# A change to a kernel

A Trainium2 kernel in raw Bass. Each change is traced through the code before it is run; then its result is given, and at the end why.

## The inputs

From the reference program:

~~~python
D_MODEL = 1024
BATCH = 1
SEQ = 128
DEPTH = 1
DEC_BATCH = 1
DEC_SEQ = 512
PAST_LEN = 128
GRID_W = 64
HEAD_DIM = 64
N_HEADS_A = D_MODEL // 2 // HEAD_DIM
N_KV_A = N_HEADS_A // 4
N_HEADS_B = D_MODEL // 2 // HEAD_DIM
N_KV_B = N_HEADS_B // 4
Q_A_W = N_HEADS_A * HEAD_DIM
KV_A_W = N_KV_A * HEAD_DIM
Q_B_W = N_HEADS_B * HEAD_DIM
KV_B_W = N_KV_B * HEAD_DIM
IN_W = Q_A_W + 2 * KV_A_W + Q_B_W + 2 * KV_B_W
MIX_W = Q_A_W + Q_B_W
BLOCK = 128
WINDOW = 128
ROPE_THETA = 10000.0
N_EXPERTS = 16
CAPACITY_FACTOR = 2
D_FF_EXPERT = D_MODEL
N_MOD = 6
EPS = 1e-6
NEG_INF = -1e30
kernel_name = 'hybrid_dit_prefix_gqa_swa_ec_moe_step'
_drawn_inputs = setup_inputs
def setup_inputs(seed: int = 0) -> dict:
    key = jax.random.key(seed)
    ks = jax.random.split(key, 24)
    f32 = jnp.float32
    def nrm(k, shape, scale=1.0):
        return jax.random.normal(k, shape, f32) * scale
    def gain(k, shape):
        return 1.0 + 0.05 * jax.random.normal(k, shape, f32)
    return {
        'x_prompt': nrm(ks[0], (BATCH, SEQ, D_MODEL)),
        'x_sample': nrm(ks[1], (DEC_BATCH, DEC_SEQ, D_MODEL)),
        'cache_a_k': nrm(ks[2], (DEC_BATCH, DEPTH, PAST_LEN, N_KV_A, HEAD_DIM)),
        'cache_a_v': nrm(ks[3], (DEC_BATCH, DEPTH, PAST_LEN, N_KV_A, HEAD_DIM)),
        'cache_b_k': nrm(ks[4], (DEC_BATCH, DEPTH, PAST_LEN, N_KV_B, HEAD_DIM)),
        'cache_b_v': nrm(ks[5], (DEC_BATCH, DEPTH, PAST_LEN, N_KV_B, HEAD_DIM)),
        'c': nrm(ks[6], (DEC_BATCH, D_MODEL)),
        'c_ctx': nrm(ks[7], (D_MODEL,)),
        'w_ada': nrm(ks[8], (DEPTH, D_MODEL, N_MOD * D_MODEL), 0.5 * D_MODEL ** -0.5),
        'b_ada': nrm(ks[9], (DEPTH, N_MOD * D_MODEL), 0.02),
        'g_pre_attn': gain(ks[10], (DEPTH, D_MODEL)),
        'w_in': nrm(ks[11], (DEPTH, D_MODEL, IN_W), D_MODEL ** -0.5),
        'g_qa': gain(ks[12], (DEPTH, HEAD_DIM)),
        'g_ka': gain(ks[13], (DEPTH, HEAD_DIM)),
        'sink_b': nrm(ks[14], (DEPTH, N_HEADS_B), 0.5),
        'w_out': nrm(ks[15], (DEPTH, MIX_W, D_MODEL), MIX_W ** -0.5),
        'g_post_attn': gain(ks[16], (DEPTH, D_MODEL)),
        'g_pre_ffn': gain(ks[17], (DEPTH, D_MODEL)),
        'w_router': nrm(ks[18], (DEPTH, D_MODEL, N_EXPERTS), D_MODEL ** -0.5),
        'w_gate': nrm(ks[19], (DEPTH, N_EXPERTS, D_MODEL, D_FF_EXPERT), D_MODEL ** -0.5),
        'w_up': nrm(ks[20], (DEPTH, N_EXPERTS, D_MODEL, D_FF_EXPERT), D_MODEL ** -0.5),
        'w_down': nrm(ks[21], (DEPTH, N_EXPERTS, D_FF_EXPERT, D_MODEL), D_FF_EXPERT ** -0.5),
        'g_post_ffn': gain(ks[22], (DEPTH, D_MODEL)),
    }
def setup_inputs(seed=0):
    import zlib
    import numpy as np
    out = dict(_drawn_inputs(seed))
    spreads = {}
    factors = {'g_qa': 3.173, 'sink_b': 8.0, 'g_post_ffn': 4.092}
    for name, (base, spread) in spreads.items():
        noise = np.random.default_rng([zlib.crc32(name.encode()), seed]).standard_normal(out[name].shape)
        drawn = base * np.exp(spread * noise) if base else spread * noise
        out[name] = jnp.asarray(drawn.astype(out[name].dtype))
    for name, factor in factors.items():
        out[name] = (out[name] * factor).astype(out[name].dtype)
    return out
~~~

## The kernel

This version passes the check below. Parts that the changes do not touch are left out, as marked.

~~~python
# ... lines 1 to 3 stand in the diff
from concourse import mybir
F32 = mybir.dt.float32
F32R = mybir.dt.float32r
I32 = mybir.dt.int32
U32 = mybir.dt.uint32
ALU = mybir.AluOpType
ACT = mybir.ActivationFunctionType
AX = mybir.AxisListType
P = 128
D = 1024
KC = D // P
CTX = 128
LAT = 512
TILES = (CTX + LAT) // P
LT = LAT // P
TOK = CTX + LAT
# ... lines 20 to 22 left out
E = 16
CAP_L = 2 * LAT // E
CAP_C = 2 * CTX // E
CPAD = 32
HALF = D // 2
QUART = D // 4
N_MOD = 6
EPS = 1e-6
# ... lines 31 to 37 stand in the diff
         + [("ada", 4, 1), ("ada", 5, 0), ("ada", 5, 1)] + [("wout", 0, h) for h in (0, 1)])
# ... lines 39 to 46 left out
HEAD_UNITS = ([(0, h + i, t) for h, t in A_PAIRS for i in (0, 1)]
              + [(1, h, t) for t in OUT_ORDER for h in range(HEADS)])
A_UNITS = TILES * HEADS
# ... lines 50 to 55 left out
KEY_AT = {-1: 2 * P, 0: 0, 1: P, 2: 3 * P, 3: 4 * P}
# ... lines 57 to 66 left out
    first, n = KEY_AT[value_blocks(g, t)[0]], key_count(g, t)
# ... lines 68 to 70 left out
def build(nc, A, out):
    ctx = ExitStack()
    with ctx:
        def sb(name, n, dt=F32):
            return ctx.enter_context(nc.sbuf_tensor(name, [P, n], dt))
# ... lines 76 to 79 left out
        def sem(name):
            return ctx.enter_context(nc.semaphore(name))
        def dram(name, shape):
            return nc.dram_tensor(name, shape, F32, kind="Internal").ap()
        ring_offset = next_offset()
        ring = sb("ring", SLOTS * UNIT)
        reg1 = sb("reg1", KC * TOK)
        qt_offset = next_offset() + 4 * KC * TOK
        reg2_qt = sb("reg2_qt", KC * TOK + 2 * PAIRS * TOK)
        reg2, qt = reg2_qt[:, 0:KC * TOK], reg2_qt[:, KC * TOK:]
# ... lines 90 to 98 stand in the diff
        gpre = sb("gpre", 2 * KC)
        colmod = sb("colmod", 4 * 2 * KC)
# ... lines 101 to 108 left out
        mhalf = sb("mhalf", 16)
        held = small[:, 110:111]
# ... lines 111 to 118 left out
        xn = reg2.rearrange("p (t d) -> p t d", t=TILES)
# ... lines 120 to 134 left out
        q_a, k_a = sb_over("q_a", HEADS * TOK, qt_offset), sb_over("k_a", 4 * (TOK + CTX), kt_offset)
        q_b = sb_over("q_b", HEADS * TOK, ring_offset)
# ... lines 137 to 143 stand in the diff
        ss1, ms1, rs1 = small[:, 0:5], small[:, 5:10], small[:, 10:15]
# ... lines 145 to 158 left out
        idxf_l, idxf_c = kt[0:E, 1184:1184 + CAP_L], kt[0:E, 1248:1248 + CAP_C]
        vals_b, idxu_b = kt[0:E, 832:832 + CAP_L], kt[0:E, 896:896 + CAP_L].bitcast(U32)
# ... lines 161 to 188 stand in the diff
            return ps[:, FIRST_BANKS[i] if i < TILES else i % 2, :]
# ... lines 190 to 227 left out
        cond_in, early_in, keys_in, consts_in = sem("cond_in"), sem("early_in"), sem("keys_in"), sem("consts_in")
# ... lines 229 to 235 stand in the diff
        x_squared, x_mean, x_rstd, x_normed = sem("x_squared"), sem("x_mean"), sem("x_rstd"), sem("x_normed")
# ... lines 237 to 246 left out
        probs_turned, pT_ready, pv_done, attn_ready = (sem("probs_turned"), sem("pT_ready"), sem("pv_done"),
                                                      sem("attn_ready"))
        gate_gained, gate_cast, gate_ready = sem("gate_gained"), sem("gate_cast"), sem("gate_ready")
# ... lines 250 to 256 left out
        aff_c_turned, which_set, lists_c_ready, lists_c_turned = (sem("aff_c_turned"), sem("which_set"),
                                                                  sem("lists_c_ready"), sem("lists_c_turned"))
        x1_ready, x1_squared, x1_mean, x1_rstd = sem("x1_ready"), sem("x1_squared"), sem("x1_mean"), sem("x1_rstd")
        xn_ready, x1_turned, h2_ready, router_done = (sem("xn_ready"), sem("x1_turned"), sem("h2_ready"),
                                                      sem("router_done"))
        rows_stored, rows_c_stored = sem("rows_stored"), sem("rows_c_stored")
        xc_turned, xc_ready, gate_c = sem("xc_turned"), sem("xc_ready"), sem("gate_c")
        rows_c_ready = sem("rows_c_ready")
        logits_ready, logits_exp, aff_ready, aff_turned = (sem("logits_ready"), sem("logits_exp"),
# ... lines 266 to 273 stand in the diff
        up_c, silu_done = sem("up_c"), sem("silu_done")
        act_l_ready, act_l_turned = sem("act_l_ready"), sem("act_l_turned")
        act_c_ready, act_c_turned = sem("act_c_ready"), sem("act_c_turned")
        actT_l_ready, actT_c_ready, y_ready = sem("actT_l_ready"), sem("actT_c_ready"), sem("y_ready")
        sum_in = [sem(f"sum_in{t}") for t in range(TILES)]
        f_squared, f_mean, f_rstd = sem("f_squared"), sem("f_mean"), sem("f_rstd")
        numbered, last_rows, put_on_ready = sem("numbered"), sem("last_rows"), sem("put_on_ready")
        down_c, y_copied_l, y_copied_c = sem("down_c"), sem("y_copied_l"), sem("y_copied_c")
        put_on, f_added, f_gated, f_ready = sem("put_on"), sem("f_added"), sem("f_gated"), sem("f_ready")
        stored = sem("stored")
        dve_step, held_ops = sem("dve_step"), sem("held_ops")
# ... lines 285 to 290 left out
        def _(sp):
# ... lines 292 to 397 left out
            sp.wait_ge(added_l, 16 * E)
# ... lines 399 to 406 stand in the diff
                dst = out[0][0] if t == 0 else out[1][0, (t - 1) * P:t * P]
# ... lines 408 to 410 left out
        def _(pe):
# ... lines 412 to 610 left out
            n_units = len(HEAD_UNITS)
            def cast_gate(n, r):
                cond, half = divmod(r, 2)
                k = 4 * n + r
                if n == 0:
                    bank = 2 + r % 2
                    if r == 0:
# ... lines 618 to 628 stand in the diff
                    row = 32 * (2 * half + q) + cond
                    last = pe.matmul(ps[:, bank, q * QUART:(q + 1) * QUART],
# ... lines 631 to 722 left out
# ... lines 723 to 729 stand in the diff
# ... lines 730 to 732 left out
            def turn_lists():
                pe.wait_ge(lists_ready, 1)
                for a in (0, 1):
# ... lines 736 to 751 stand in the diff
                if odd:
                    pe.wait_ge(slot_in[SLOTS + half], pair * 16 + 16)
                else:
                    pe.wait_ge(slot_in[half], pair * 16 + 16 * (LOADS[half] + 1))
            def product_l(s, o, x):
                w = ring_slot(s).rearrange("p (c n) -> p c n", c=4)
                hf = s % 2
# ... lines 759 to 765 stand in the diff
            def product_c(s, o, x):
                w = ring_slot(s).rearrange("p (c n) -> p c n", c=4)
                hf = s % 2
# ... lines 769 to 805 stand in the diff
                                        ident[:, :])
                last.then_inc(act_c_turned, 1)
                pe.wait_ge(act_l_ready, e + 1)
# ... lines 809 to 895 stand in the diff
# ... lines 896 to 911 left out
        def _(act):
# ... lines 913 to 956 left out
            def high_part(k):
                act.wait_ge(qk_turned, k + 1)
# ... lines 959 to 965 stand in the diff
            for i in range(3 * TILES):
                s, t = divmod(i, TILES)
# ... lines 968 to 1005 left out
            def copy_gate(n, r):
                cond, half = divmod(r, 2)
# ... lines 1008 to 1014 stand in the diff
# ... lines 1015 to 1037 left out
            def copy_x1(o, half):
                t = OUT_ORDER[o]
                act.wait_ge(x1_turned, 2 * o + half + 1)
                act.activation(h2T[:, 4 * half:4 * half + 4, t * P:(t + 1) * P],
                               out_at(o)[:, half, :].rearrange("p (c n) -> p c n", c=4), ACT.Copy).then_inc(h2_ready, 1)
# ... lines 1043 to 1047 left out
            def normalise_x1(o):
                t = OUT_ORDER[o]
                act.wait_ge(x1_rstd, o + 1)
                act.activation(xn[:, t, :], xr[:, t, :], ACT.Identity, scale=rs2[:, t:t + 1]).then_inc(xn_ready, 1)
            def store_rows(o):
# ... lines 1053 to 1063 stand in the diff
                k = u // 2
# ... lines 1065 to 1067 left out
                act.activation(pT[:, k % 2, u % 2, 0:n], two[2][:, 0:n], ACT.Copy).then_inc(pT_ready, 1)
# ... lines 1069 to 1097 left out
            square_x1_half(1)
# ... lines 1099 to 1109 stand in the diff
                act.activation(s_c, ps[:, 2, 0:QUART], ACT.Silu).then_inc(silu_done, 1)
            def silu_l(e):
                act.wait_ge(gate_b, e + 1)
                act.activation(s_l, ps[:, 0, :], ACT.Silu).then_inc(silu_done, 1)
            def copy_turned_c(e):
                act.wait_ge(act_c_turned, e + 1)
                act.activation(aT_c.rearrange("p j q s -> p (j q s)"), ps[:, 4, QUART:], ACT.Copy).then_inc(actT_c_ready, 1)
            def copy_turned_l(e):
                act.wait_ge(act_l_turned, e + 1)
                act.activation(aT_l.rearrange("p j h s -> p (j h s)"), ps[:, 7, :], ACT.Copy).then_inc(actT_l_ready, 1)
# ... lines 1120 to 1130 left out
            modulate_c(1)
            copy_turned_c(0)
# ... lines 1133 to 1139 stand in the diff
            copy_turned_c(E - 1)
            copy_turned_l(E - 1)
            act.wait_ge(added_l, 16 * E)
            act.wait_ge(added_c, 16 * E)
            act.wait_ge(down_c, 1)
            act.activation(y_c, ps[:, 4, 0:QUART], ACT.Copy).then_inc(y_copied_c, 1)
# ... lines 1146 to 1162 left out
        def _(dve):
            chain = [0]
            def link(ins):
                ins.then_inc(dve_step, 1)
                chain[0] += 1
                dve.wait_ge(dve_step, chain[0])
# ... lines 1169 to 1460 left out
            link(dve.tensor_copy(affs_c[0], ps[0:E, 1, 0:CTX]))
# ... lines 1462 to 1471 stand in the diff
            select_a(0, 4)
            logits_of(3)
            select_a(4, 5)
# ... lines 1475 to 1480 stand in the diff
            gate_half(1)
# ... lines 1482 to 1495 left out
            link(dve.tensor_tensor(from_a, vals_l, back_vals, ALU.is_ge))
            link(dve.scalar_tensor_tensor(idxf_l, idxf_l, -2.0 * P, back_idx, ALU.add, ALU.subtract))
# ... lines 1498 to 1527 stand in the diff
                dve.wait_ge(silu_done, e * 2 + 2)
                dve.wait_ge(up_b, e + 1)
                dve.tensor_tensor(a_l, s_l, ps[:, 1, :], ALU.mult).then_inc(act_l_ready, 1)
            def activations(e):
                dve.wait_ge(up_c, e + 1)
                dve.wait_ge(silu_done, e * 2 + 2)
                activations_c()
                activations_l(e)
            def weigh(e):
# ... lines 1537 to 1568 stand in the diff
# ... lines 1569 to 1606 left out
        def _(pool):
            pool.memset(zeros, 0.0).then_inc(zeros_set, 1)
            pool.wait_ge(mhalf_set, 1)
            def root(dst, mean, n, ready, done, count):
                pool.wait_ge(ready, count)
                pool.tensor_tensor(dst, mean, mhalf[:, 0:n], ALU.pow).then_inc(done, 1)
# ... lines 1613 to 1615 left out
# ... lines 1616 to 1639 stand in the diff
                pool.wait_ge(ready, counts[1])
                pool.tensor_tensor(dst, mean, mhalf[:, 0:1], ALU.pow).then_inc(done, 1)
# ... lines 1642 to 1645 left out
            def last_root(ss, ms, rs, squared, done, ready):
                t = OUT_ORDER[TILES - 1]
                pool.wait_ge(squared, TILES + 1)
                pool.tensor_tensor(ms[:, t + 1:t + 2], ss[:, t:t + 1], ss[:, t + 1:t + 2], ALU.add).then_inc(ready, 1)
                pool.wait_ge(ready, TILES)
# ... lines 1651 to 1723 stand in the diff
# ... lines 1724 to 1731 left out
    half = DH // 4
# ... lines 1733 to 1764 left out
~~~

## The check

Each version is built for the chip and then run in the instruction-level simulator with its race detector on. The run must end, and the outputs must be finite and agree with the reference within bounds. A version can fail by a data race, a semaphore race, a deadlock, NaN or inf, wrong values, a read of memory that it has not written, or a refusal by the build. The simulator fills memory that was never written with NaN and refuses most reads of bytes that still belong to an earlier tile. The race detector takes semaphore waits and drains, with what follows from them, as order. Queue order serves between TensorE's matmuls and transposes, except in the row-tile case below; on another engine it does not order a compute instruction's write after an earlier compute instruction's read, whatever the distance. It also counts as data races, when nothing orders them, two engines on one PSUM bank and 32-partition quadrant, reads included; two matmuls from different row tiles of one tiling mode into one bank and quadrant; and two Pool instructions in which different Q7 cores both read or both write the same 16 partitions, the cores being counted from each operand's start partition. A wait on an engine's compute instruction covers its earlier compute instructions. Most reads of SBUF or PSUM bytes last written under another tensor's name are refused, padding included.

## Change 1, to the kernel above

~~~diff
--- before.py
+++ after.py
@@ -1,3 +1,4 @@
+import itertools
 from contextlib import ExitStack
 import numpy as np
 import concourse.bass as bass
@@ -31,7 +32,7 @@
 SLOTS = 6
 UNIT = 4096
 NEG = -1e30
-CTX_ROWS = 4 * CTX + 4 * (CPAD - CAP_C)
+GROUP = E // 2
 MOD_HALVES = [(m, a) for a in (0, 1) for m in (0, 1)]
 UNITS = ([("half", 0, 0), ("half", 1, 0), ("win", 0, 0), ("half", 0, 1), ("half", 1, 1), ("win", 1, 0)]
          + [("ada", m, h) for m in (2, 3) for h in (0, 1)] + [("ada", 4, 0), ("win", 2, 0)]
@@ -90,9 +91,8 @@
         reg3 = sb("reg3", KC * TOK)
         kt_offset = next_offset()
         kt = sb("kt", 2 * 2 * (TOK + CTX))
-        v_lat = sb("v_lat", LT * 256)
-        kv_ctx = sb("kv_ctx", 512)
-        cache = sb("cache", 4 * P)
+        values_in = sb("values_in", LT * 256 + 512 + 4 * P + CAP_C)
+        v_lat, kv_ctx, cache = values_in[:, 0:1024], values_in[:, 1024:1536], values_in[:, 1536:2048]
         ident = sb("ident", P)
         mod = sb("mod", N_MOD * QUART)
         gpost = sb("gpost", 2 * QUART)
@@ -137,7 +137,7 @@
         k_b = sb_over("k_b", 4 * (TOK + CTX), ring_offset + 4 * HEADS * TOK)
         qT = [v[:, :].rearrange("p (h n) -> p h n", h=HEADS) for v in (q_a, q_b)]
         kT = [v[:, :].rearrange("p (b n) -> p b n", b=4) for v in (k_a, k_b)]
-        vl = v_lat[:, :].rearrange("p (t n) -> p t n", t=LT)
+        vl = v_lat.rearrange("p (t n) -> p t n", t=LT)
         gate_rows = qt[:, 3072:3072 + 2 * D].rearrange("p (c n) -> p c n", c=2)
         cmod = colmod[:, :].rearrange("p (m c k) -> p m c k", m=4, c=2)
         modq = mod[:, :].rearrange("p (m n) -> p m n", m=N_MOD)
@@ -161,28 +161,28 @@
         back_vals, back_idx, from_a = kt[0:E, 960:960 + CAP_L], kt[0:E, 160:160 + CAP_L], kt[0:E, 512:512 + CAP_L]
         lists = kt[0:E, 1280:1280 + 4 * P].rearrange("e (a r) -> e a r", a=4)
         which_l = kt[0:E, 1884:1884 + P].rearrange("e (h r) -> e h r", h=2)
-        which_c = kt[0:E, 512:512 + 4 * CAP_C].rearrange("e (q r) -> e q r", q=4)
+        apart_c = kt[0:E, 256:256 + 2 * P].rearrange("e (f r) -> e f r", f=E)
         row_l = kt[:, 1800:1800 + E + 2].bitcast(I32)
         row_c = kt[:, 1820:1820 + E + 2].bitcast(I32)
         g_l, g_c = kt[:, 1840:1840 + E], kt[:, 1856:1856 + E]
-        get_l, get_c = kt[:, 1872:1873].bitcast(I32), kt[:, 1873:1874].bitcast(I32)
-        put_l, put_c = kt[:, 1874:1875].bitcast(I32), kt[:, 1875:1876].bitcast(I32)
-        xg_c, xg_l = reg1[:, 0:256], reg1[:, 1792:2304]
-        xT_l = [v.rearrange("p (j h s) -> p j h s", j=4, h=2) for v in (reg1[:, 2304:2816], kt[:, 2048:2560])]
-        xT_c = [v.rearrange("p (j q s) -> p j q s", j=2, q=4) for v in (reg1[:, 256:512], kt[:, 2560:2816])]
-        s_c, s_l = reg1[:, 640:896], reg1[:, 2816:3328]
-        a_c, a_l = reg1[:, 896:1152], reg1[:, 3328:3840]
-        aT_c = reg1[:, 1280:1536].rearrange("p (j q s) -> p j q s", j=2, q=4)
-        aT_l = reg1[:, 3840:4352].rearrange("p (j h s) -> p j h s", j=4, h=2)
-        y_c, y_l = reg1[:, 1536:1792], reg1[:, 4352:4864]
+        get_l, get_c = kt[:, 2012:2020].bitcast(I32), kt[:, 1876:1878].bitcast(I32)
+        xg_c, xg_l = mod[:, 0:D], reg1[:, 0:D]
+        xT_l = [v.rearrange("p (c n) -> p c n", c=KC) for v in (reg1[:, 1024:2048], kt[:, 2048:3072])]
+        xT_c = values_in[:, 0:2 * D].rearrange("p (g c n) -> p g c n", g=2, c=KC)
+        s_l, a_l = reg1[:, 2048:2560], reg1[:, 2560:3072]
+        aT_l = reg1[:, 3072:3584].rearrange("p (j h s) -> p j h s", j=4, h=2)
+        s_c, a_c = reg1[:, 3584:3840], reg1[:, 3840:4096]
+        aT_c = reg1[:, 4096:4352].rearrange("p (j q s) -> p j q s", j=2, q=4)
+        y_l, y_c = reg1[:, 4352:4864], reg1[:, 4864:5120]
+        put_l, put_c = mod[0:CAP_L, 0:D], kt[0:CAP_C, 0:D]
         squares = ring[:, 2 * D:2 * UNIT].rearrange("p (t d) -> p t d", d=D)
-        number_l, number_c = ring[:, 0:LAT], ring[:, LAT:TOK]
+        number = ring[:, 0:LAT]
         put_on_l, put_on_c = ring[:, D:D + LAT], ring[:, D + LAT:D + TOK]
         last_row_l, last_row_c = kt[:, 1880:1881], kt[:, 1881:1882]
         gated = ring[:, 2 * UNIT:2 * UNIT + TILES * D].rearrange("p (t d) -> p t d", t=TILES)
         zeros = qt[:, 0:QUART]
-        rows_l, rows_c = dram("rows_l", [2 * LAT, HALF]), dram("rows_c", [CTX_ROWS, QUART])
-        sum_l, sum_c = dram("sum_l", [2 * LAT, HALF]), dram("sum_c", [CTX_ROWS, QUART])
+        rows_l, rows_c = dram("rows_l", [LAT, D]), dram("rows_c", [CTX, D])
+        sum_l, sum_c = dram("sum_l", [LAT, D]), dram("sum_c", [CTX, D])
         ps = ctx.enter_context(nc.psum_tensor("ps", [P, 8, 512], F32))
         flat = ps[:, :, :].rearrange("p b n -> p (b n)")
         def projected(i):
@@ -229,7 +229,7 @@
         win0_in = [sem("win0_in0"), sem("win0_in1")]
         x_loaded = [sem(f"x_loaded{t}") for t in range(TILES)]
         slot_in = [sem(f"slot_in{s}") for s in range(SLOTS + 2)]
-        zeros_set, pad_cleared = sem("zeros_set"), sem("pad_cleared")
+        zeros_set = sem("zeros_set")
         mhalf_set = sem("mhalf_set")
         doubled_ready = sem("doubled_ready")
         silu_cleared, silu_ready = sem("silu_cleared"), sem("silu_ready")
@@ -266,8 +266,8 @@
                                                            sem("aff_ready"), sem("aff_turned"))
         lists_ready, lists_turned, rows_ready = sem("lists_ready"), sem("lists_turned"), sem("rows_ready")
         pad_set = sem("pad_set")
-        get_copied, gathered_l, gathered_c = sem("get_copied"), sem("gathered_l"), sem("gathered_c")
-        put_copied, added_l, added_c = sem("put_copied"), sem("added_l"), sem("added_c")
+        gathered_l, gathered_c, added_l, added_c = (sem("gathered_l"), sem("gathered_c"), sem("added_l"),
+                                                    sem("added_c"))
         xe_turned, xe_scaled, xe_ready = sem("xe_turned"), sem("xe_scaled"), sem("xe_ready")
         gate_a, gate_b, up_a, up_b, down_a, down_b = (sem(n) for n in (
             "gate_a", "gate_b", "up_a", "up_b", "down_a", "down_b"))
@@ -399,8 +399,7 @@
             sp.wait_ge(added_c, 16 * E)
             sp.wait_ge(gate_b, E)
             for t in range(TILES):
-                src = (sum_c[0:4 * CTX].rearrange("(p q) n -> p (q n)", q=4) if t == 0 else
-                       sum_l[2 * (t - 1) * P:2 * t * P].rearrange("(p q) n -> p (q n)", q=2))
+                src = sum_c if t == 0 else sum_l[(t - 1) * P:t * P]
                 sp.dma_start(total[:, t, :], src).then_inc(sum_in[t], 16)
             for t in range(TILES):
                 sp.wait_ge(f_ready, t + 1)
@@ -618,11 +617,11 @@
                         pe.wait_ge(gate_gained, 1)
                         pe.wait_ge(exp_done, A_UNITS)
                 else:
-                    bank = 4 + r % 2
+                    bank = 1 + 2 * (r % 2)
                     if r == 0:
                         pe.wait_ge(gate_gained, 2)
-                        pe.wait_ge(pT_ready, n_units)
-                        pe.wait_ge(h2_ready, 2 * TILES - 2)
+                        pe.wait_ge(h2_ready, 2 * TILES)
+                        pe.wait_ge(rows_c_ready, 3)
                 if r >= 2:
                     pe.wait_ge(gate_ready, k - 1)
                 for q in (0, 1):
@@ -723,7 +722,10 @@
             project_out(4, KC + 4, 2 * KC)
             pe.wait_ge(lists_c_ready, 1)
             for a in (2, 3):
-                last = pe.transpose(ps[:, 1, a * E:(a + 1) * E], lists[:, a, :], ident[0:E, 0:E])
+                pe.transpose(ps[:, 1, a * E:(a + 1) * E], lists[:, a, :], ident[0:E, 0:E])
+            for g in (0, 1):
+                last = pe.matmul(ps[:, 1, 4 * E + g:4 * E + g + 1], apart_c[:, g * GROUP:(g + 1) * GROUP, :],
+                                 mhalf[0:E, 0:1], start=True, stop=True)
             last.then_inc(lists_c_turned, 1)
             turn_x1(4, 0)
             turn_x1(4, 1)
@@ -736,16 +738,17 @@
                     last = pe.transpose(ps[:, 0, a * E:(a + 1) * E], lists[:, a, :], ident[0:E, 0:E])
                 last.then_inc(lists_turned, 1)
             G, U, GC, Y, YC, TX, TC, TA = (ps[:, b, :] for b in range(8))
-            def turn_rows_c(n):
-                pe.wait_ge(gathered_c, n * 16 + 16)
-                for j in range(2):
-                    last = pe.transpose(TC[:, j * P:(j + 1) * P], xg_c[:, j * P:(j + 1) * P], ident[:, :])
-                return last
-            def turn_rows_l(n):
-                pe.wait_ge(gathered_l, n * 16 + 16)
-                for j in range(4):
-                    last = pe.transpose(TX[:, j * P:(j + 1) * P], xg_l[:, j * P:(j + 1) * P], ident[:, :])
-                last.then_inc(xe_turned, 1)
+            def turn_rows_c(g):
+                pe.wait_ge(gathered_c, g * 16 + 16)
+                for c in range(KC):
+                    last = pe.transpose(ps[:, 5 + c // 4, c % 4 * P:(c % 4 + 1) * P], xg_c[:, c * P:(c + 1) * P], ident[:, :])
+                last.then_inc(xc_turned, 1)
+            def turn_rows_l(pair):
+                pe.wait_ge(gathered_l, pair * 16 + 16)
+                for c in range(KC):
+                    last = pe.transpose(ps[:, 5 + c // 4, c % 4 * P:(c % 4 + 1) * P], xg_l[:, c * P:(c + 1) * P], ident[:, :])
+                    if c % 4 == 3:
+                        last.then_inc(xe_turned, 1)
             def weight_in(s, e):
                 pe.wait_ge(slot_in[s], e * 16 + 16 * (LOADS[s] + 1))
             def gate_in(half, pair, odd):
@@ -759,7 +762,7 @@
                 for j in range(4):
                     for n in (0, 1):
                         for r in (0, 32):
-                            last = pe.matmul(o[64 * n + r:64 * n + r + 32, :], x[:, j, hf, r:r + 32],
+                            last = pe.matmul(o[64 * n + r:64 * n + r + 32, :], x(4 * hf + j, r),
                                              w[:, j, n * HALF:(n + 1) * HALF],
                                              start=(hf == 0 and j == 0), stop=(hf == 1 and j == 3))
                 return last
@@ -769,37 +772,45 @@
                 for j in range(4):
                     c = 4 * hf + j
                     for q in range(4):
-                        last = pe.matmul(o[32 * q:32 * q + 32, :], x[:, c % 2, c // 2, :],
+                        last = pe.matmul(o[32 * q:32 * q + 32, :], x(c),
                                          w[:, j, q * QUART:(q + 1) * QUART], start=(c == 0), stop=(c == KC - 1))
                 return last
-            def gate_l(pair, odd, half):
-                gate_in(half, pair, odd)
-                product_l(SLOTS * odd + half, G, xT_l[odd]).then_inc((gate_a, gate_b)[half], 1)
-            def gate_product(pair, odd, half):
-                gate_in(half, pair, odd)
-                product_c(SLOTS * odd + half, GC[:, 0:QUART], xT_c[odd])
-                gate_l(pair, odd, half)
+            def rows_of(e):
+                return lambda c, r: xT_l[e // 2 % 2][:, c, e % 2 * CAP_L + r:e % 2 * CAP_L + r + 32]
+            def context_of(e):
+                first = e // GROUP * D + e % GROUP * CAP_C
+                return lambda c: values_in[:, first + c * P:first + c * P + 32]
+            acts_l = lambda c, r: aT_l[:, c % 4, c // 4, r:r + 32]
+            acts_c = lambda c: aT_c[:, c % 2, c // 2, :]
+            def gate_l(e, half):
+                gate_in(half, e // 2, e % 2)
+                pe.wait_ge(xe_ready, e // 2 * 2 + 1 + half)
+                product_l(SLOTS * (e % 2) + half, G, rows_of(e)).then_inc((gate_a, gate_b)[half], 1)
+            def gate_product(e, half):
+                gate_in(half, e // 2, e % 2)
+                product_c(SLOTS * (e % 2) + half, GC[:, 0:QUART], context_of(e))
+                gate_l(e, half)
             def last_context():
                 pe.wait_ge(put_on_ready, 1)
                 pe.wait_ge(y_copied_c, 1)
                 pe.wait_ge(silu_done, 2 * E)
                 pe.wait_ge(actT_l_ready, E)
                 for q in range(4):
-                    last = pe.matmul(ps[:, (0, 1, 2, 5)[q], 0:QUART], put_on_c[32 * q:32 * q + 32, :],
-                                     y_c[32 * q:32 * q + 32, :], start=True, stop=True)
+                    last = pe.matmul(ps[:, (0, 1, 2, 5)[q], 0:QUART], put_on_c[32 * q:32 * q + CAP_C, :],
+                                     y_c[32 * q:32 * q + CAP_C, :], start=True, stop=True)
                 last.then_inc(put_on, 1)
-            def expert(e, odd, following, ahead=True, final=False):
+            def expert(e):
+                final = e == E - 1
                 weight_in(2, e)
                 pe.wait_ge(silu_done, e * 2 + 2)
-                product_c(2, GC[:, QUART:], xT_c[odd])
-                product_l(2, U, xT_l[odd]).then_inc(up_a, 1)
+                product_c(2, GC[:, QUART:], context_of(e))
+                product_l(2, U, rows_of(e)).then_inc(up_a, 1)
                 weight_in(3, e)
-                product_c(3, GC[:, QUART:], xT_c[odd]).then_inc(up_c, 1)
-                product_l(3, U, xT_l[odd]).then_inc(up_b, 1)
+                product_c(3, GC[:, QUART:], context_of(e)).then_inc(up_c, 1)
+                product_l(3, U, rows_of(e)).then_inc(up_b, 1)
                 pe.wait_ge(act_c_ready, e + 1)
-                if following:
-                    pe.wait_ge(xe_ready, e + 2)
-                    gate_product(*following, 0)
+                if not final:
+                    gate_product(e + 1, 0)
                 pe.wait_ge(y_ready, e + 1)
                 for j in range(2):
                     last = pe.transpose(YC[:, QUART + j * P:QUART + (j + 1) * P], a_c[:, j * P:(j + 1) * P],
@@ -809,87 +820,78 @@
                 for j in range(4):
                     last = pe.transpose(TA[:, j * P:(j + 1) * P], a_l[:, j * P:(j + 1) * P], ident[:, :])
                 last.then_inc(act_l_turned, 1)
-                if ahead:
+                if e % 2 == 0 and e + 2 < E:
                     pe.wait_ge(xe_ready, e + 2)
-                    turn_rows_c(e + 2)
-                    turn_rows_l(e + 2)
-                if following:
-                    gate_product(*following, 1)
+                    turn_rows_l(e // 2 + 1)
+                if not final:
+                    gate_product(e + 1, 1)
                 weight_in(4, e)
                 pe.wait_ge(actT_c_ready, e + 1)
-                product_c(4, YC[:, 0:QUART], aT_c)
+                product_c(4, YC[:, 0:QUART], acts_c)
                 if final:
                     weight_in(5, e)
-                    product_c(5, YC[:, 0:QUART], aT_c).then_inc(down_c, 1)
+                    product_c(5, YC[:, 0:QUART], acts_c).then_inc(down_c, 1)
                     pe.wait_ge(actT_l_ready, e + 1)
-                    product_l(4, Y, aT_l).then_inc(down_a, 1)
+                    product_l(4, Y, acts_l).then_inc(down_a, 1)
                     last_context()
-                    product_l(5, Y, aT_l).then_inc(down_b, 1)
+                    product_l(5, Y, acts_l).then_inc(down_b, 1)
                     return
                 pe.wait_ge(actT_l_ready, e + 1)
-                product_l(4, Y, aT_l).then_inc(down_a, 1)
+                product_l(4, Y, acts_l).then_inc(down_a, 1)
                 weight_in(5, e)
-                product_c(5, YC[:, 0:QUART], aT_c)
-                product_l(5, Y, aT_l).then_inc(down_b, 1)
+                product_c(5, YC[:, 0:QUART], acts_c)
+                product_l(5, Y, acts_l).then_inc(down_b, 1)
             pe.wait_ge(logits_ready, TILES)
-            turn_rows_c(0).then_inc(xc_turned, 1)
+            turn_rows_c(0)
             for r in (0, 1):
                 cast_gate(1, r)
             pe.wait_ge(xc_ready, 1)
             for half in (0, 1):
                 gate_in(half, 0, 0)
-                last = product_c(half, GC[:, 0:QUART], xT_c[0])
+                last = product_c(half, GC[:, 0:QUART], context_of(0))
             last.then_inc(gate_c, 1)
             for r in (2, 3):
                 cast_gate(1, r)
-            turn_rows_c(1).then_inc(xc_turned, 1)
+            turn_rows_c(1)
             pe.wait_ge(silu_done, 1)
             weight_in(2, 0)
-            product_c(2, GC[:, QUART:], xT_c[0])
+            product_c(2, GC[:, QUART:], context_of(0))
             weight_in(3, 0)
-            product_c(3, GC[:, QUART:], xT_c[0])
-            pe.wait_ge(xc_ready, 2)
+            product_c(3, GC[:, QUART:], context_of(0))
             gate_in(0, 0, 1)
-            product_c(SLOTS, GC[:, 0:QUART], xT_c[1])
+            product_c(SLOTS, GC[:, 0:QUART], context_of(1))
             turn_lists()
             gate_in(1, 0, 1)
-            product_c(SLOTS + 1, GC[:, 0:QUART], xT_c[1]).then_inc(up_c, 1)
-            pe.wait_ge(gate_ready, 8)
+            product_c(SLOTS + 1, GC[:, 0:QUART], context_of(1)).then_inc(up_c, 1)
             pe.wait_ge(act_c_ready, 1)
             for j in range(2):
                 last = pe.transpose(YC[:, QUART + j * P:QUART + (j + 1) * P], a_c[:, j * P:(j + 1) * P], ident[:, :])
             last.then_inc(act_c_turned, 1)
             weight_in(4, 0)
             pe.wait_ge(actT_c_ready, 1)
-            product_c(4, YC[:, 0:QUART], aT_c)
+            product_c(4, YC[:, 0:QUART], acts_c)
+            pe.wait_ge(xc_ready, 2)
             turn_rows_l(0)
             weight_in(5, 0)
-            product_c(5, YC[:, 0:QUART], aT_c)
-            pe.wait_ge(xe_ready, 1)
-            gate_l(0, 0, 0)
-            turn_rows_l(1)
-            gate_l(0, 0, 1)
-            product_l(2, U, xT_l[0]).then_inc(up_a, 1)
-            product_l(3, U, xT_l[0]).then_inc(up_b, 1)
+            product_c(5, YC[:, 0:QUART], acts_c)
+            pe.wait_ge(gate_ready, 8)
+            gate_l(0, 0)
+            gate_l(0, 1)
+            product_l(2, U, rows_of(0)).then_inc(up_a, 1)
+            product_l(3, U, rows_of(0)).then_inc(up_b, 1)
             pe.wait_ge(silu_done, 2)
-            pe.wait_ge(xe_ready, 2)
-            gate_l(0, 1, 0)
+            gate_l(1, 0)
             pe.wait_ge(act_l_ready, 1)
             for j in range(4):
                 last = pe.transpose(TA[:, j * P:(j + 1) * P], a_l[:, j * P:(j + 1) * P], ident[:, :])
             last.then_inc(act_l_turned, 1)
-            turn_rows_c(2)
-            turn_rows_l(2)
-            gate_l(0, 1, 1)
+            turn_rows_l(1)
+            gate_l(1, 1)
             pe.wait_ge(actT_l_ready, 1)
-            product_l(4, Y, aT_l).then_inc(down_a, 1)
-            product_l(5, Y, aT_l).then_inc(down_b, 1)
-            expert(1, 1, (1, 0))
-            for pair in range(1, E // 2 - 1):
-                expert(pair * 2, 0, (pair, 1))
-                expert(pair * 2 + 1, 1, (pair + 1, 0))
-            expert(E - 2, 0, (E // 2 - 1, 1), ahead=False)
-            expert(E - 1, 1, None, ahead=False, final=True)
+            product_l(4, Y, acts_l).then_inc(down_a, 1)
+            product_l(5, Y, acts_l).then_inc(down_b, 1)
+            for e in range(1, E):
+                expert(e)
             def total_onto(t, n):
                 pe.wait_ge(sum_in[t], 16)
                 pe.matmul(sums_at(t)[:, n, :], ident[:, :], total[:, t, n * HALF:(n + 1) * HALF], start=True, stop=False)
@@ -959,7 +961,6 @@
                 if k == TILES + 1:
                     act.wait_ge(added_l, 16)
                     act.wait_ge(added_c, 16)
-                    act.wait_ge(pad_cleared, 16)
                 for src, high, low in parts_of(k):
                     last = act.activation(high, src, ACT.Copy)
                 last.then_inc(qkT_act, 1)
@@ -1008,7 +1009,7 @@
                 act.wait_ge(gate_cast, 4 * n + r + 1)
                 if n:
                     act.wait_ge(x1_ready, TILES + 1)
-                bank = (4 + r % 2) if n else (2 + r % 2)
+                bank = (1 + 2 * (r % 2)) if n else (2 + r % 2)
                 act.activation(gate_rows[:, cond, half * HALF:(half + 1) * HALF], ps[:, bank, :],
                                ACT.Copy).then_inc(gate_ready, 1)
             def square_out(o):
@@ -1053,11 +1054,9 @@
                 t = OUT_ORDER[o]
                 act.wait_ge(xn_ready, o + 1)
                 if t == 0:
-                    act.dma_start(rows_c[0:4 * CTX].rearrange("(p q) n -> p (q n)", q=4), xn[:, 0, :])\
-                        .then_inc(rows_c_stored, 16)
+                    act.dma_start(rows_c, xn[:, 0, :]).then_inc(rows_c_stored, 16)
                 else:
-                    act.dma_start(rows_l[2 * (t - 1) * P:2 * t * P].rearrange("(p q) n -> p (q n)", q=2),
-                                  xn[:, t, :]).then_inc(rows_stored, 16)
+                    act.dma_start(rows_l[(t - 1) * P:t * P], xn[:, t, :]).then_inc(rows_stored, 16)
             def copy_pT(u):
                 g, h, t = HEAD_UNITS[u]
                 act.wait_ge(probs_turned, u + 1)
@@ -1099,11 +1098,10 @@
             normalise_x1(4)
             store_rows(4)
             exp_logits(4)
-            def modulate_c(n):
-                act.wait_ge(xc_turned, n + 1)
+            def modulate_c(g):
+                act.wait_ge(xc_turned, g + 1)
                 for c in range(KC):
-                    q, j = divmod(c, 2)
-                    last = act.activation(xT_c[n][:, j, q, :], ps[:, 6, j * P + q * CPAD:j * P + (q + 1) * CPAD], ACT.Identity,
+                    last = act.activation(xT_c[:, g, c, :], ps[:, 5 + c // 4, c % 4 * P:(c % 4 + 1) * P], ACT.Identity,
                                           bias=cmod[:, 2, 0, c:c + 1], scale=cmod[:, 3, 0, c:c + 1])
                 last.then_inc(xc_ready, 1)
             def silu_c():
@@ -1133,7 +1131,7 @@
             silu_l(0)
             copy_turned_l(0)
             silu_gate(1)
-            with act.Fori(1, E - 1) as e:
+            for e in range(1, E - 1):
                 copy_turned_c(e)
                 copy_turned_l(e)
                 silu_gate(e + 1)
@@ -1462,10 +1460,12 @@
             for r in range(CAP_C // 8):
                 top_eight(affs_c[r % 2], affs_c[1 - r % 2], vals_c, idxu_c, r, CAP_C)
             link(dve.tensor_copy(idxf_c, idxu_c))
-            dve.wait_ge(which_set, 8)
+            dve.wait_ge(pad_set, 4)
             by_quarter = lambda v: v.unsqueeze(1).to_broadcast([E, 4, CAP_C])
             spread = lambda a: lists[:, a, :].rearrange("e (q r) -> e q r", q=4)[:, :, 0:CAP_C]
-            link(dve.scalar_tensor_tensor(spread(2), by_quarter(idxf_c), 4.0, which_c, ALU.mult, ALU.add))
+            dve.tensor_tensor(apart_c, idxf_c.unsqueeze(1).to_broadcast([E, E, CAP_C]),
+                              ident[0:E, 0:E].unsqueeze(2).to_broadcast([E, E, CAP_C]), ALU.mult)
+            dve.tensor_copy(spread(2), by_quarter(idxf_c))
             dve.tensor_copy(spread(3), by_quarter(vals_c)).then_inc(lists_c_ready, 1)
             dve.wait_ge(aff_turned, 1)
             link(dve.tensor_copy(affs[0], ps[0:E, 0, 0:2 * P]))
@@ -1475,6 +1475,7 @@
             affinities(3)
             select_a(5, 6)
             dve.wait_ge(lists_c_turned, 1)
+            dve.tensor_scalar(get_c, ps[:, 1, 4 * E:4 * E + 2], -2.0, None, ALU.mult).then_inc(rows_c_ready, 1)
             dve.tensor_copy(row_c[:, 0:E], ps[:, 1, 2 * E:3 * E]).then_inc(rows_c_ready, 1)
             dve.tensor_copy(g_c, ps[:, 1, 3 * E:4 * E]).then_inc(rows_c_ready, 1)
             gate_half(0)
@@ -1498,30 +1499,26 @@
             link(dve.tensor_tensor(idxf_l, idxf_l, from_a, ALU.mult))
             link(dve.tensor_tensor(idxf_l, idxf_l, back_idx, ALU.add))
             by_half = lambda v: v.unsqueeze(1).to_broadcast([E, 2, CAP_L])
-            dve.scalar_tensor_tensor(lists[:, 0, :].rearrange("e (h r) -> e h r", h=2), by_half(idxf_l), 2.0, which_l,
-                                     ALU.mult, ALU.add)
+            dve.tensor_scalar(lists[:, 0, :].rearrange("e (h r) -> e h r", h=2), by_half(idxf_l), 2.0 * P, None, ALU.add)
             dve.tensor_tensor(lists[:, 1, :].rearrange("e (h r) -> e h r", h=2), by_half(vals_l), by_half(back_vals),
                               ALU.max).then_inc(lists_ready, 1)
             dve.wait_ge(lists_turned, 1)
+            for odd in (0, 1):
+                half = slice(CAP_L * odd, CAP_L * (odd + 1))
+                last = dve.tensor_copy(get_l[half, :], ps[half, 0, odd:E:2])
+            last.then_inc(rows_ready, 1)
             dve.tensor_copy(row_l[:, 0:E], ps[:, 0, 0:E]).then_inc(rows_ready, 1)
             dve.tensor_copy(g_l, ps[:, 0, E:2 * E]).then_inc(y_ready, 1)
-            def modulate(n, odd, context=True):
-                dve.wait_ge(xe_turned, n + 1)
-                tx = ps[:, 5, :].rearrange("p (j h s) -> p j h s", j=4, h=2)
-                tc = ps[:, 6, 0:QUART].rearrange("p (j q s) -> p j q s", j=2, q=4)
-                by_l = [cmod[:, m, 1, :].rearrange("p (h j) -> p j h", h=2).unsqueeze(3).to_broadcast([P, 4, 2, CAP_L])
-                        for m in (2, 3)]
-                by_c = [cmod[:, m, 0, :].rearrange("p (q j) -> p j q", q=4).unsqueeze(3).to_broadcast([P, 2, 4, CPAD])
-                        for m in (2, 3)]
-                last = dve.tensor_tensor(xT_l[odd], tx, by_l[1], ALU.mult)
-                if context:
-                    last = dve.tensor_tensor(xT_c[odd], tc, by_c[1], ALU.mult)
-                last.then_inc(xe_scaled, 1)
-                dve.wait_ge(xe_scaled, n + 1)
-                last = dve.tensor_tensor(xT_l[odd], xT_l[odd], by_l[0], ALU.add)
-                if context:
-                    last = dve.tensor_tensor(xT_c[odd], xT_c[odd], by_c[0], ALU.add)
-                last.then_inc(xe_ready, 1)
+            def modulate(pair):
+                x = xT_l[pair % 2]
+                turned_rows = ps[:, 5:7, :].rearrange("p b (j n) -> p (b j) n", j=4)
+                by = [cmod[:, m, 1, :].unsqueeze(2).to_broadcast([P, KC, P]) for m in (2, 3)]
+                for b in (0, 1):
+                    k = slice(4 * b, 4 * b + 4)
+                    dve.wait_ge(xe_turned, 2 * pair + b + 1)
+                    dve.tensor_tensor(x[:, k, :], turned_rows[:, k, :], by[1][:, k, :], ALU.mult).then_inc(xe_scaled, 1)
+                    dve.wait_ge(xe_scaled, 2 * pair + b + 1)
+                    dve.tensor_tensor(x[:, k, :], x[:, k, :], by[0][:, k, :], ALU.add).then_inc(xe_ready, 1)
             def activations_c():
                 dve.tensor_tensor(a_c, s_c, ps[:, 2, QUART:], ALU.mult).then_inc(act_c_ready, 1)
             def activations_l(e):
@@ -1537,32 +1534,34 @@
                 dve.wait_ge(down_b, e + 1)
                 dve.wait_ge(added_l, e * 16 + 16)
                 dve.wait_ge(added_c, e * 16 + 16)
-                dve.tensor_scalar(y_l, ps[:, 3, :], g_l[:, bass.ds(e, 1)], None, ALU.mult)
-                dve.tensor_scalar(y_c, ps[:, 4, 0:QUART], g_c[:, bass.ds(e, 1)], None, ALU.mult).then_inc(y_ready, 1)
+                for n in (0, 1):
+                    rows = slice(CAP_L * n, CAP_L * (n + 1))
+                    dve.tensor_scalar(put_l[:, n * HALF:(n + 1) * HALF], ps[rows, 3, :], g_l[rows, e:e + 1], None, ALU.mult)
+                for q in range(4):
+                    rows = slice(32 * q, 32 * q + CAP_C)
+                    last = dve.tensor_scalar(put_c[:, q * QUART:(q + 1) * QUART], ps[rows, 4, 0:QUART], g_c[rows, e:e + 1],
+                                             None, ALU.mult)
+                last.then_inc(y_ready, 1)
             dve.wait_ge(up_c, 1)
             activations_c()
-            modulate(0, 0, context=False)
-            modulate(1, 1, context=False)
+            modulate(0)
             activations_l(0)
-            modulate(2, 0)
+            modulate(1)
             weigh(0)
-            activations(1)
-            modulate(3, 1)
-            weigh(1)
-            with dve.Fori(1, E // 2 - 1) as pair:
-                for odd in (0, 1):
-                    activations(pair * 2 + odd)
-                    modulate(pair * 2 + odd + 2, odd)
-                    weigh(pair * 2 + odd)
+            for e in range(1, E - 2):
+                activations(e)
+                if e % 2 == 0:
+                    modulate(e // 2 + 1)
+                weigh(e)
             activations(E - 2)
             weigh(E - 2)
             dve.tensor_copy(last_row_l, row_l[:, E - 1:E])
             dve.tensor_copy(last_row_c, row_c[:, E - 1:E]).then_inc(last_rows, 1)
             dve.wait_ge(last_rows, 1)
-            dve.wait_ge(numbered, 6)
+            dve.wait_ge(numbered, 1)
             dve.wait_ge(gate_b, E)
-            dve.tensor_scalar(put_on_l, number_l, last_row_l, g_l[:, E - 1:E], ALU.is_equal, ALU.mult)
-            dve.tensor_scalar(put_on_c, number_c, last_row_c, g_c[:, E - 1:E], ALU.is_equal, ALU.mult)\
+            dve.tensor_scalar(put_on_l, number, last_row_l, g_l[:, E - 1:E], ALU.is_equal, ALU.mult)
+            dve.tensor_scalar(put_on_c, number[:, 0:CTX], last_row_c, g_c[:, E - 1:E], ALU.is_equal, ALU.mult)\
                 .then_inc(put_on_ready, 1)
             activations(E - 1)
             def gate_sum(t):
@@ -1616,24 +1615,17 @@
             pool.wait_ge(zeros_set, 1)
             pool.dma_start(sum_l.rearrange("(p a) (b n) -> p (a b) n", p=P, n=QUART),
                            zeros.unsqueeze(1).to_broadcast([P, 16, QUART])).then_inc(added_l, 16)
-            pool.dma_start(sum_c.rearrange("(p a) n -> p a n", p=64),
-                           zeros[0:64].unsqueeze(1).to_broadcast([64, CTX_ROWS // 64, QUART])).then_inc(added_c, 16)
-            pool.dma_start(rows_c[4 * CTX:CTX_ROWS], zeros[0:CTX_ROWS - 4 * CTX]).then_inc(pad_cleared, 16)
+            pool.dma_start(sum_c.rearrange("p (b n) -> p b n", n=QUART),
+                           zeros.unsqueeze(1).to_broadcast([P, 4, QUART])).then_inc(added_c, 16)
             for i in range(2 * TILES):
                 heads = 2 if i < TILES else HEADS
                 root(rsh[:, 0:heads], msh[:, 0:heads], heads, head_mean, head_rstd, i + 1)
             pool.wait_ge(scores_done, A_UNITS)
-            pool.iota(lists[:, 2, :].rearrange("e (q r) -> e q r", q=4)[:, :, CAP_C:], [[CPAD - CAP_C, 4], [1, CPAD - CAP_C]],
-                      base=4 * CTX, channel_multiplier=0, allow_small_or_imprecise_dtypes=True).then_inc(pad_set, 1)
-            pool.memset(lists[:, 3, :].rearrange("e (q r) -> e q r", q=4)[:, :, CAP_C:], 0.0).then_inc(pad_set, 1)
+            for a in (2, 3):
+                pool.memset(lists[:, a, :].rearrange("e (q r) -> e q r", q=4)[:, :, CAP_C:], 0.0).then_inc(pad_set, 1)
             pool.memset(kt[:, 1800:1840].bitcast(I32), 0).then_inc(pad_set, 1)
-            for h in (0, 1):
-                pool.memset(which_l[:, h, :], float(h) + 4.0 * P).then_inc(which_set, 1)
-            for q in range(4):
-                pool.memset(which_c[:, q, :], float(q)).then_inc(which_set, 1)
             pool.wait_ge(pad_set, 3)
-            pool.wait_ge(which_set, 6)
-            pool.memset(held, 0.0).then_inc(which_set, 2)
+            pool.memset(held, 0.0).then_inc(pad_set, 1)
             def mean_and_root(dst, mean, total, squared, done, ready, counts):
                 pool.wait_ge(squared, counts[0])
                 pool.tensor_scalar(mean, total, EPS, None, ALU.add).then_inc(ready, 1)
@@ -1651,73 +1643,48 @@
                 pool.tensor_scalar(ms[:, t:t + 1], ms[:, t + 1:t + 2], EPS, None, ALU.add).then_inc(ready, 1)
                 pool.wait_ge(ready, TILES + 1)
                 pool.tensor_tensor(rs[:, t:t + 1], ms[:, t:t + 1], mhalf[:, 0:1], ALU.pow).then_inc(done, 1)
-            def hold(pool):
+            holds = itertools.count()
+            def hold():
+                n = next(holds)
+                if n:
+                    pool.wait_ge(held_ops, n)
                 pool.tensor_tensor(held, mhalf[:, 0:1], mhalf[:, 1:2], ALU.add).then_inc(held_ops, 1)
-            def gather_l(n, copied):
-                pool.tensor_copy(get_l, row_l[:, bass.ds(n, 1)]).then_inc(get_copied, 1)
-                pool.wait_ge(get_copied, copied)
-                hold(pool)
-                pool.indirect_dma_start(xg_l, None, rows_l, bass.IndirectOffsetOnAxis(ap=get_l, axis=0))\
+            def gather_l(pair):
+                hold()
+                pool.indirect_dma_start(xg_l, None, rows_l, bass.IndirectOffsetOnAxis(ap=get_l[:, pair:pair + 1], axis=0))\
                     .then_inc(gathered_l, 16)
-            def gather_c(n, copied):
-                pool.tensor_copy(get_c, row_c[:, bass.ds(n, 1)]).then_inc(get_copied, 1)
-                pool.wait_ge(get_copied, copied)
-                hold(pool)
-                pool.indirect_dma_start(xg_c, None, rows_c, bass.IndirectOffsetOnAxis(ap=get_c, axis=0))\
-                    .then_inc(gathered_c, 16)
-            def gather(n):
-                pool.tensor_copy(get_l, row_l[:, bass.ds(n, 1)])
-                pool.tensor_copy(get_c, row_c[:, bass.ds(n, 1)]).then_inc(get_copied, 1)
-                pool.wait_ge(get_copied, n + 3)
-                hold(pool)
-                pool.indirect_dma_start(xg_l, None, rows_l, bass.IndirectOffsetOnAxis(ap=get_l, axis=0))\
-                    .then_inc(gathered_l, 16)
-                pool.indirect_dma_start(xg_c, None, rows_c, bass.IndirectOffsetOnAxis(ap=get_c, axis=0))\
+            def gather_c(g):
+                hold()
+                pool.indirect_dma_start(xg_c, None, rows_c, bass.IndirectOffsetOnAxis(ap=get_c[:, g:g + 1], axis=0))\
                     .then_inc(gathered_c, 16)
             last_root(sso, mso, rso, o_squared, o_rstd, o_mean)
             pool.wait_ge(rows_c_ready, 1)
             pool.wait_ge(rows_c_stored, 16)
-            pool.wait_ge(pad_cleared, 16)
-            pool.wait_ge(router_done, TILES - 1)
-            gather_c(0, 1)
+            gather_c(0)
             last_root(ss2, ms2, rs2, x1_squared, x1_rstd, x1_mean)
             pool.wait_ge(xc_turned, 1)
-            gather_c(1, 2)
+            gather_c(1)
             pool.wait_ge(rows_ready, 1)
             pool.wait_ge(rows_stored, 16 * LT)
-            gather_l(0, 3)
-            pool.wait_ge(xe_turned, 1)
-            gather_l(1, 4)
-            pool.wait_ge(xe_turned, 2)
-            pool.wait_ge(xc_turned, 2)
-            gather(2)
+            pool.wait_ge(router_done, TILES)
+            gather_l(0)
+            pool.wait_ge(rows_ready, 2)
             def scatter(e):
                 pool.wait_ge(added_l, e * 16 + 16)
                 pool.wait_ge(added_c, e * 16 + 16)
-                pool.tensor_copy(put_l, row_l[:, bass.ds(e, 1)])
-                pool.tensor_copy(put_c, row_c[:, bass.ds(e, 1)]).then_inc(put_copied, 1)
-                pool.wait_ge(put_copied, e + 1)
                 pool.wait_ge(y_ready, e + 2)
-                hold(pool)
-                pool.indirect_dma_start(sum_l, bass.IndirectOffsetOnAxis(ap=put_l, axis=0), y_l, None,
+                hold()
+                pool.indirect_dma_start(sum_l, bass.IndirectOffsetOnAxis(ap=row_l[0:CAP_L, e:e + 1], axis=0), put_l, None,
                                         compute_op=ALU.add).then_inc(added_l, 16)
-                pool.indirect_dma_start(sum_c, bass.IndirectOffsetOnAxis(ap=put_c, axis=0), y_c, None,
+                pool.indirect_dma_start(sum_c, bass.IndirectOffsetOnAxis(ap=row_c[0:CAP_C, e:e + 1], axis=0), put_c, None,
                                         compute_op=ALU.add).then_inc(added_c, 16)
-            with pool.Fori(0, E - 3) as e:
-                pool.wait_ge(xe_turned, e + 3)
-                gather(e + 3)
+            for e in range(E - 1):
+                if e % 2 == 0 and e + 2 < E:
+                    pool.wait_ge(xe_turned, e + 2)
+                    gather_l(e // 2 + 1)
                 scatter(e)
-            scatter(E - 3)
-            scatter(E - 2)
             pool.wait_ge(gate_b, E - 1)
-            pool.wait_ge(held_ops, 2 * E + 1)
-            for h in (0, 1):
-                pool.iota(number_l[64 * h:64 * h + 64, :], [[2, LAT]], base=h, channel_multiplier=0,
-                          allow_small_or_imprecise_dtypes=True).then_inc(numbered, 1)
-            for q in range(4):
-                pool.wait_ge(numbered, 2 + q)
-                pool.iota(number_c[32 * q:32 * q + 32, :], [[4, CTX]], base=q, channel_multiplier=0,
-                          allow_small_or_imprecise_dtypes=True).then_inc(numbered, 1)
+            pool.iota(number, [[1, LAT]], base=0, channel_multiplier=0, allow_small_or_imprecise_dtypes=True).then_inc(numbered, 1)
             for t in range(TILES):
                 pool.wait_ge(f_squared, t + 1)
                 pool.tensor_scalar(msf[:, t:t + 1], ssf[:, t:t + 1], EPS, None, ALU.add).then_inc(f_mean, 1)
~~~

### Trace

1. The hunks in order.
 - `itertools` import. `GROUP` = 8 replaces `CTX_ROWS`.
 - `values_in` (1024+512+512+16 = 2064 columns) replaces `v_lat`, `kv_ctx` and `cache`, which become views; `vl` follows.
 - Views: `which_c` becomes `apart_c`; `get_l`/`get_c` move and widen; `xg_c`/`put_l` go onto `mod`, `put_c` onto `kt`, `xT_c` onto `values_in`, and reg1 is repacked. DRAM rows become whole rows of D.
 - Semaphores: `pad_cleared`, `get_copied` and `put_copied` go.
 - SP: the sum sources change.
 - PE: `cast_gate` banks 1/3; list matmuls into bank 1; `turn_rows_*` into banks 5 and 6; operand lambdas; a rewritten expert sequence.
 - ACT: a removed wait, gate banks, row stores, `modulate_c` by group, an unrolled loop.
 - DVE: `apart_c`, `get_c`, `get_l`, `modulate(pair)`, `weigh` into `put_*`, an unrolled loop, `number`.
 - Pool: clears, memsets, a counted `hold`, gathers per pair or group, scatters, one iota.

2. Context list arithmetic. `apart_c` holds idx times an identity, [16, 16, 16]. The matmul with lhsT `apart_c[:, g*8:(g+1)*8, :]` has 16 x 128 stationary elements, and the rhs is `mhalf[0:E, 0:1]`. That column serves as the exponent in the root's `ALU.pow`, so it is -0.5. Output row 16f+r is then -0.5 times the index of expert 8g+f, and `-2.0` restores it. `idxf_c` is linked before it is read, and `lists_c_ready` on the later DVE instruction covers `apart_c`. The transposes into bank 1 precede in PE order, and the matmul flags clear bits, not data. This place holds.

3. `pad_set`: two memsets of lists, one of kt, then `held` gives 4; DVE waits 4. Pool's own wait for 3 comes before the fourth. The old `which_set` increments go, and so do the printed waits on them. The counts agree.

4. Does `rows_c_ready` still mean what its waiters need? `get_c` gives 1, `row_c` 2, `g_c` 3. Pool's `gather_c(0)` waits for 1 and reads only `get_c`. PE waits for 3 before `cast_gate(1, 0)` writes bank 1, so those DVE reads of bank 1 are finished. The wait `h2_ready, 2 * TILES` covers the copies of x1. Closed.

5. Latent gathers. `get_l[half, :]` copies `ps[half, 0, odd:E:2]`: 64 partitions by 8, giving even experts on rows 0-63 and odd ones on 64-127. `by_half` put the list on both halves, so the values are there. `xe_turned` rises by 2 per pair. Pool at e=0 waits 2 and gathers pair 1; at e=2 waits 4 and gathers pair 2; at e=12 waits 14 and gathers pair 7. Each wait means both halves of `xg_l` have been turned, so overwriting it is ordered.

6. Banks 5 and 6. `turn_rows_c(1)` stands behind `xc_ready, 1`. `turn_rows_l(0)` stands behind `xc_ready, 2`. `turn_rows_l(1)` follows `gate_l(0, 1)`, which waits `xe_ready, 2`. In `expert(2)` the wait is 4 and the pair is 2; in `expert(12)` it is 14 and the pair 7. DVE's `modulate` reads bank 5 after count 2*pair+1 and bank 6 after 2*pair+2, so it never reads the bank PE is filling. The PSUM rule on bank and quadrant collisions in the Trainium skill is met here.

7. Does a rewrite of `xT_l` meet a late reader? `modulate(2)` writes `xT_l[0]` after `activations(2)`, whose `up_b, 3` is behind every product of experts 0 and 1. Pair 7 comes after `activations(12)`, and pair 5 is finished by then. Closed.

8. Is there a cycle? For e=2, PE needs gather 2; Pool reaches it after `scatter(1)`, which needs `weigh(1)`, which needs `down_b` of expert 1, already issued ahead. For e=0, Pool gathers pair 1 before `scatter(0)`, so DVE's `modulate(1)` can precede `weigh(0)`. At the end, Pool scatters 0 to 14, and `added_*` reaches 16*16 counting the clear. No deadlock.

9. `weigh` writes `put_l` on `mod[0:64]` from PSUM rows 0-63 and 64-127, with `g_l[rows]` at the same partition start, and `put_c` on 16 partitions from four quadrants. The waits on `added_*` protect the previous scatter's source. `y_ready` is 1 from `g_l` and e+2 after `weigh(e)`. PE has turned `xg_c` long before `put_l` lands on it. Fine.

10. `context_of(e)` returns 32 columns although an expert has 16: `values_in[:, first + c * P:first + c * P + 32]`, first = e//8*1024 + e%8*16.
 - e=0, c=0: columns 0:32, group 0, written by `modulate_c(0)`.
 - e=7, c=7: first = 112, columns 1008:1040; 1024:1040 belongs to group 1, written by `modulate_c(1)` and ordered by the earlier `xc_ready, 2`.
 - e=15, c=7: first = 1024+112 = 1136, plus 896 gives 2032:2064.
 The last case stays inside the allocation of 2064 but takes in columns 2048:2064.

11. Who writes 2048:2064? `modulate_c` writes `xT_c[:, g, c, :]`, and `xT_c` is `values_in[:, 0:2 * D]`, ending at 2047. `v_lat`, `kv_ctx` and `cache` end at 1024, 1536 and 2048. Lines outside the diff cannot name `values_in`, which is a new name, and no diff line memsets its tail. The `sb_over` views shown lie on the qt, kt and ring offsets; `kt` has 3072 columns and `k_a` uses exactly 4 * 768 = 3072, so none reaches past `kt` into it. The 16 columns are therefore never written.

12. When is the read? `expert(14)` calls `gate_product(15, 1)`, half 1, hence hf=1, and j=3 gives c=7: `product_c(7, GC[:, 0:QUART], context_of(15))` loads 2032:2064 as the stationary operand. `expert(15)` repeats it in slot 3. The unwritten columns feed output rows 16-31 of each quadrant. Those rows are discarded by `put_on_c[32 * q:32 * q + CAP_C, :]`, but the read itself happens on every schedule, and NaN fill would also enter `s_c` and `a_c` on the way.

13. Weighing. Order, counts and banks close in the places traced. The certain fault is the matmul operand of expert 15 that spans 16 columns nobody wrote. It should be met as a read of unwritten memory, before any NaN could show in an output; the rival reading is E, from the same bytes.

Verdict before the run: it reads memory that it has not written, or goes out of bounds (chance of passing: 5 in 100).

### Result

The version read memory that it had not written, or went out of bounds.

~~~text
RuntimeError: Attempt to read data for sbuf tensor values_in (id: 11) accessed memory that's partially uninitialized
~~~

## Trying a fix

Steps 10 to 12 found it. The message's `values_in` is read by `product_c(7, GC[:, 0:QUART], context_of(15))` at columns 2032:2064; "partially" fits the sixteen unwritten ones, 2048:2064. The message prints no column. A repair can write those sixteen on all partitions, ordered before PE's read.

~~~diff
--- before.py
+++ after.py
@@ -1605,4 +1605,5 @@
         @block.gpsimd
         def _(pool):
+            pool.memset(values_in[:, 2 * D:2 * D + CAP_C], 0.0)
             pool.memset(zeros, 0.0).then_inc(zeros_set, 1)
             pool.wait_ge(mhalf_set, 1)
~~~

The clear is covered by Pool's existing wait on `zeros_set`; `gather_c(0)` follows that wait, and `gathered_c` reaches PE before any context product. No count or space total changes, and no printed line writes those columns. Zero gives zero in rows 16-31, which `put_on_c` and `y_c` slices leave out. The remaining risk is a fault hidden behind the stopped run, such as `apart_c` sharing `kt` columns with a view in a left-out line. Chance of passing: 77 in 100.

The patched version passed the check.

The run confirms that clearing `values_in[:, 2 * D:2 * D + CAP_C]` cures the fault and that the simulator meets no second one; the patched version was not run on a chip. The packing stays, at the price of one Pool memset. "Zero gives zero in rows 16-31" is false: for c = 0 to 6 those rows also take in expert 8's columns of chunk c + 1. They are still dropped. The feared `apart_c` clash did not show.

## Why change 1 failed

The deciding rule, that unwritten bytes may as a rule not be read, comes from the stated check. In the older kernel `modulate_c` and `modulate` wrote all 32 columns of each chunk of `xT_c`, so nothing was read beyond them. On a chip, finite stale bytes would reach only rows 16 to 31 of each quadrant, which `CAP_C`-row slices drop; stale NaN passing through the transposes is not settled here (not run).

The trace in hindsight. The forecast was right. Steps 10 to 12 decided it, and they hold. Step 2 rests on a left-out line: the fill of `mhalf` is not printed, and -0.5 is inferred from `ALU.pow` and the `-2.0`. Step 9 likewise leaves the earlier users of `mod`, now under `xg_c`, unexamined. The patched version's pass supports both for the simulator, as it keeps these lines. The trace named no second fault.

To carry over. When packed operands replace padded ones but matmuls still take a fixed, wider slice, compute the last slice's end for the last index and find who writes the columns past the last owner; enlarging the allocation fills nothing.
